# A change to a kernel

A Trainium2 kernel in raw Bass. Each change is traced through the code before it is run; then its result is given, and at the end why.

## The inputs

From the reference program:

~~~python
D_MODEL = 1024
BATCH = 1
SEQ = 256
DEPTH = 2
N_MIXERS = 2
N_CONV = (DEPTH + 1) // 2
N_ATTN = DEPTH // 2
CONV_WIDTH = 31
N_HEADS = 8
HEAD_DIM = D_MODEL // (2 * N_HEADS)
V_DIM = 2 * HEAD_DIM
Q_BLOCK = 128
NUM_BUCKETS = 32
MAX_EXACT = NUM_BUCKETS // 2
MAX_DISTANCE = 128
D_FF = int(math.ceil(8 * D_MODEL / 3 / 256) * 256)
PLE_DIM = 256
EPS = 1e-6
DEPTH_2 = 1
CHUNK = 64
SGU_BLOCK = 128
D_A = 1024
A_GROUPS = 8
A_GROUP_DIM = D_A // A_GROUPS
D_B = 1024
POOL_WINDOWS = (2, 4, 8, 16)
B_GROUPS = len(POOL_WINDOWS)
B_GROUP_DIM = D_B // B_GROUPS
D_C = 1024
CONV_WIDTH_2 = 3
N_BRANCH = 3
SPLIT_SIZES = (D_A, D_A, D_A, D_B, D_B, D_C, D_C, D_C, D_C, N_BRANCH * D_MODEL)
N_IN = sum(SPLIT_SIZES)
SPLIT_OFFSETS = tuple(int(o) for o in np.cumsum(SPLIT_SIZES)[:-1])
RMS_EPS = 1e-6
LN_EPS = 1e-5
_drawn_inputs = setup_inputs
def setup_inputs(seed=0):
    out = dict(first_inputs(seed))
    for name, value in second_inputs(seed + 1).items():
        if name != "x":
            out[name + "_2"] = value
    return out
def setup_inputs(seed=0):
    import zlib
    import numpy as np
    out = dict(_drawn_inputs(seed))
    spreads = {}
    factors = {'conv_b_pw1': 3.064,
     'conv_ln_b': 3.394,
     'attn_q_norm_g': 2.681,
     'attn_k_norm_g': 2.743,
     'attn_lambda_k2': 4.135,
     'ple_norm_g': 5.14,
     'sgu_ln_g_2': 8.0,
     'sgu_ln_b_2': 48.807,
     'sgu_b_2': 8.0,
     'pool_b_2': 8.0,
     'pool_scale_2': 3.62,
     'conv_b_2': 50.073,
     'attn_lambda_k1': 2.856}
    for name, (base, spread) in spreads.items():
        noise = np.random.default_rng([zlib.crc32(name.encode()), seed]).standard_normal(out[name].shape)
        drawn = base * np.exp(spread * noise) if base else spread * noise
        out[name] = __import__('jax').numpy.asarray(drawn.astype(out[name].dtype))
    for name, factor in factors.items():
        out[name] = (out[name] * factor).astype(out[name].dtype)
    return out
~~~

## The kernel

This version passes the check below. Parts that the changes do not touch are left out, as marked.

~~~python
import math
from contextlib import ExitStack
import numpy as np
import concourse.bass as bass
from concourse import mybir
F32 = mybir.dt.float32
F32R = mybir.dt.float32r
I32 = mybir.dt.int32
ALU = mybir.AluOpType
ACT = mybir.ActivationFunctionType
AX = mybir.AxisListType.X
P = 128
SEQ, D = 256, 1024
TT = SEQ // P
KB = D // P
# ... lines 16 to 18 left out
HEADS = 8
HD = 64
NBUCKET = 32
EPS = 1e-6
LN_EPS_2 = 1e-5
LAMBDA_INIT = 0.8 - 0.6 * math.exp(-0.3)
NEG = -1e30
WINDOWS = (2, 4, 8, 16)
HALF = 2048
# ... lines 28 to 33 stand in the diff
          ("wout", 4)]
G, NPIECE = {}, 0
for _name, _n in STREAM:
    G[_name] = NPIECE
# ... lines 38 to 50 left out
POOL_LO = (*range(2, 11), G["ffn0"] + 34, G["ffn1"] + 34)
PW_AT = {f: q for q, f in enumerate(PW_ORDER)}
# ... lines 53 to 58 stand in the diff
        def sb(name, shape, dt=F32):
            return ctx.enter_context(nc.sbuf_tensor(name, shape, dt))
# ... lines 61 to 66 left out
        x_hi = sb("x_hi", [P, KB, SEQ], F32R)
        x_lo = sb("x_lo", [P, KB, SEQ], F32R)
        z_hi = sb("z_hi", [P, KB, SEQ], F32R)
        z_lo = sb("z_lo", [P, KB, SEQ], F32R)
# ... lines 71 to 73 left out
        st = sb("st", [P, 96])
        st2 = sb("st2", [P, 64])
# ... lines 76 to 79 left out
        bias_row = sb("bias_row", [HEADS, 384])
# ... lines 81 to 104 left out
        row_b2 = view(8432, D)
        p_t0 = view(9456, 2, SEQ)
# ... lines 107 to 122 left out
        qk_v, qk_tmp = view(7168, 16), view(7184, 16)
# ... lines 124 to 160 left out
        def S(name):
            if name not in ev:
                ev[name] = sem(name)
            return ev[name]
# ... lines 165 to 169 left out
        def col(name, i=0, n=1):
            return prm[:, PCOL[name] + i:PCOL[name] + i + n]
# ... lines 172 to 176 left out
        def _(sp):
            for t in range(TT):
                sp.dma_start(h[:, t, :], x_tok[t * P:(t + 1) * P, :]).then_inc(S(f"ld_h{t}"), 16)
# ... lines 180 to 185 stand in the diff
                sp.dma_start(out[t * P:(t + 1) * P, :], av[:, t, :]).then_inc(S("stored"), 16)
            sp.wait_ge(S("stored"), 16 * TT)
        def bcast(src, i, n=1):
            return bass.AP(src.tensor, i * D, [[0, P], [D, n], [1, D]]) if n > 1 else \
                bass.AP(src.tensor, i * D, [[0, P], [1, D]])
        @block.tensor
        def _(pe):
# ... lines 193 to 198 left out
            def end(key, b, ins, piece=None, release=None):
                if release is None:
                    frees[b] += 1
                    release = (bank_free[b], frees[b])
# ... lines 203 to 214 left out
            def tok(ap, k, t):
                return ap[:, k, t * P:(t + 1) * P]
# ... lines 217 to 223 stand in the diff
                    for t in range(TT):
                        b = t
                        if ready:
                            ready(a, t)
# ... lines 228 to 233 stand in the diff
                        if a == 1:
                            end((key, t), b, ins, g0 + 1 if t == 1 else None, release(t) if release else None)
                        elif t == 1:
                            ins.then_inc(w_used, 1)
                        for step in hooks.get((a, t), ()):
                            step()
                    if a == 0 and between:
                        between()
            def transpose_job(key, src, wait, gain, direct=False):
# ... lines 243 to 254 left out
            def h_release(m, n):
                return lambda t: (S("h_done"), 4 * m + 2 * n + t + 1)
            def h_job(m, n, t):
                transpose_job((m, n, t), h[:, t, n * 512:(n + 1) * 512], (S("h_done"), 4 * m + 2 * n + t + 1), True,
                              m in DIRECT)
            def h_jobs(m, n):
                for t in range(TT):
                    h_job(m, n, t)
            def ready_from(m):
                def ready(a, t):
# ... lines 265 to 280 left out
            def feature_piece(key, g, b, release=None, ready=None):
                lo_ready(pe, g)
                begin(b)
                for c in range(2):
                    for k in range(KB):
                        if ready and c == 0 and k % 4 == 0:
                            ready(k // 4)
                        w = slice(k * 256 + c * P, k * 256 + (c + 1) * P)
                        ins = mm3(banks[b][:, c * SEQ:(c + 1) * SEQ], w_hi[:, g % SPLIT, w], w_lo[:, g % SPLIT, w],
# ... lines 290 to 296 stand in the diff
                    n = job_no[("hid", layer, i)] = len(job_no)
                    b = 2 + n % 2
# ... lines 299 to 332 left out
                for i in range(GU):
                    token_chunk(("gu", layer, i), g0 + gu_at(i), x_hi, x_lo, ready=ready_from(m) if i == 0 else None,
                                release=lambda t: (S("hidden"), 2 * (GU * layer + i) + t + 1),
                                between=(lambda: hidden_job(i - 1)) if i else None,
                                hooks=later(m, 1) if i == 0 else {})
# ... lines 338 to 340 left out
            def ple(layer, m):
                g0 = G[f"ple{layer}"]
# ... lines 343 to 361 left out
            def pw1(f):
                q = PW_AT[f]
                feature_piece(("pw1", f), G["pw1"] + q, (0, 1, 4, 7)[q % 4], (S("u"), q + 1),
                              ready=(lambda n: wait_job(("x", n, 0), ("x", n, 1))) if q == 0 else None)
# ... lines 366 to 375 left out
            def mean_of(f, first=False, last=False):
                if first:
                    begin(0)
                if f < CONV_PE:
                    pe.wait_ge(S("conv"), f + 1)
                else:
                    pe.wait_ge(S("conv_pe"), f - CONV_PE + 1)
# ... lines 383 to 400 stand in the diff
            for f in range(KB):
                pe.wait_ge(S("y_sq"), f // 2 + 1)
                ins = pe.matmul(banks[7][:, 0:SEQ], inv_d, sq[:, f, :], start=f == 0, stop=f == KB - 1)
# ... lines 404 to 412 stand in the diff
            def logits(hd):
                def go():
# ... lines 415 to 422 left out
            def group_logits(hd):
                def go():
                    hg = hd // 4
                    wait_job(("qk", hg, 0, 0), ("qk", hg, 0, 1), ("qk", hg, 1, 0), ("qk", hg, 1, 1))
# ... lines 427 to 461 left out
            token_chunk(("q", 1), g + 4, x_hi, x_lo,
                        hooks={(0, 1): [qk_jobs(0, 0)], (1, 0): [qk_jobs(0, 1)], (1, 1): [group_logits(0), logits(1)]})
            token_chunk(("k", 1), g + 6, x_hi, x_lo,
                        hooks={(0, 0): [logits(2)], (0, 1): [weights(0)], (1, 0): [logits(3)]})
            token_chunk(("v", 0), g + 8, x_hi, x_lo, release=lambda t: (S("v_copied"), t + 1),
                        hooks={(0, 0): [weights(1)], (0, 1): [qk_jobs(1, 0)], (1, 0): [weights(2)]})
            token_chunk(("v", 1), g + 10, x_hi, x_lo, release=lambda t: (S("v_copied"), t + 3),
                        hooks={(0, 0): [qk_jobs(1, 1)], (0, 1): [group_logits(4), logits(5)],
# ... lines 470 to 482 left out
            for name in ("av", "au"):
                for n in range(2):
                    token_chunk((name, n), G[name] + 2 * n, x_hi, x_lo,
                                ready=ready_from(5) if name == "av" and n == 0 else None,
                                hooks=later(5, 1) if name == "av" and n == 0 else {})
# ... lines 488 to 555 left out
            for n in range(2):
                token_chunk(("wb", n), G["wb"] + 2 * n, z_hi, z_lo, ready=job_ready("yb") if n == 0 else None,
                            hooks={(0, 0): [y_jobs("yb", au, 1)]} if n == 0 else {})
# ... lines 559 to 568 left out
            for n in range(2):
                token_chunk(("wout", n), G["wout"] + 2 * n, x_hi, x_lo, ready=job_ready("merged") if n == 0 else None,
                            hooks={(0, 0): [y_jobs("merged", merged, 1)]} if n == 0 else {},
                            release=h_release(6, n))
        def take(eng, key):
            s, v, b, _ = filled[key]
            eng.wait_ge(s, v)
            return banks[b], bank_free[b]
# ... lines 577 to 579 left out
        def _(pool):
            n = [0]
            def link(ins):
                n[0] += 1
                ins.then_inc(pool_step, 1)
                pool.wait_ge(pool_step, n[0])
# ... lines 586 to 598 left out
            pool.tensor_tensor(st2[:, 48:50], st2[:, 60:62], st2[:, 56:58], ALU.pow).then_inc(S("x_r"), 1)
            def build_taps(i):
                at = PCOL["dw_q"] + ROUNDS * QUADS * i
                pool.tensor_tensor(taps_of[:, i, :, :, :].rearrange("p q j c -> p (q j) c"),
                                   lanes.unsqueeze(1).to_broadcast([P, ROUNDS * QUADS, LANE]),
                                   prm[:, at:at + ROUNDS * QUADS].unsqueeze(2).to_broadcast([P, ROUNDS * QUADS, LANE]),
                                   ALU.mult).then_inc(S("taps_built"), 1)
            def low(g):
                pool.wait_ge(hi_done, g + 1)
                pool.tensor_tensor(w_lo[:, g % SPLIT, :], raw[:, g % RAW, :], w_hi[:, g % SPLIT, :].bitcast(F32),
                                   ALU.subtract).then_inc(S("lo_pool"), 1)
# ... lines 610 to 633 stand in the diff
                .then_inc(S("ld_toep"), 16)
# ... lines 635 to 640 stand in the diff
            low(G["ffn1"] + 34)
            pool.wait_ge(S("ld_sgu"), 32)
# ... lines 643 to 647 left out
            pool.dma_start(pool_row, bcast(rows, 3, 2)).then_inc(S("ld_pool"), 16)
# ... lines 649 to 651 left out
            pool.dma_start(final_row, bcast(rows, 5)).then_inc(S("ld_final"), 16)
            for t in range(TT):
# ... lines 654 to 656 left out
                pool.tensor_tensor(st2[:, 12 + t:13 + t], st2[:, 58 + t:59 + t], st2[:, 56:57], ALU.pow).then_inc(S("out_r"), 1)
        @block.scalar
        def _(act):
            fed = [0]
            def feed(to):
                while fed[0] <= min(to, NPIECE - 1):
                    g = fed[0]
                    act.wait_ge(raw_loaded[g % RAW], 16 * (g // RAW + 1))
                    if g >= SPLIT:
                        act.wait_ge(w_used, g - SPLIT + 1)
                    act.activation(w_hi[:, g % SPLIT, :], raw[:, g % RAW, :], ACT.Copy).then_inc(hi_done, 1)
                    fed[0] += 1
            def ahead(g):
                feed(g + SPLIT - 1)
            tables = [0]
            def table(func):
                c = 10 + tables[0]
                tables[0] += 1
                act.activation(st[:, c:c + 1], ident[:, 0:1], func)
            def split_hi(key, dst, k0, w):
                freed(act, ("tr",) + key)
                src = stage[:, job_no[key] % 2, :].rearrange("p (k c) -> p k c", k=4)
                act.activation(dst[:, k0:k0 + 4, w], src, ACT.Copy).then_inc(S("t_hi"), 1)
# ... lines 680 to 692 stand in the diff
                    if 4 * m + 2 * n >= 2:
                        act.wait_ge(S("h_ss"), 4 * m + 2 * n + t - 1)
                    act.activation((junk if m < 6 else junk_f)[:, t * 512:(t + 1) * 512], h[:, t, n * 512:(n + 1) * 512],
                                   ACT.Square, accum_out=st[:, 4 * (m % 2) + 2 * n + t:4 * (m % 2) + 2 * n + t + 1]) \
                       .then_inc(S("h_ss"), 1)
            def plain_hi(key, dst, k0, w):
                bank, _ = take(act, ("tr",) + key)
                src = bank[:, :].rearrange("p (k c) -> p k c", k=4)
                act.activation(dst[:, k0:k0 + 4, w], src, ACT.Copy).then_inc(S("t_hi"), 1)
            def ffn(layer, m, gname):
                g0 = G[f"ffn{layer}"]
                def hidden_hi(i):
                    bank, _ = take(act, ("tr", "hid", layer, i))
                    k0 = (2 * i) % KB
                    act.activation(z_hi[:, k0:k0 + 2, :], bank[:, :].rearrange("p (k s) -> p k s", k=2),
                                   ACT.Copy).then_inc(S("t_hi"), 1)
                for i in range(GU):
# ... lines 710 to 716 left out
                    for t in range(TT):
                        bank, _ = take(act, (("gu", layer, i), t))
                        if i:
                            act.wait_ge(S("hidden"), 2 * (GU * layer + i - 1) + t + 1)
                        act.activation(silu_t[:, t, :], bank[:, 0:256], ACT.Silu,
                                       scale=st2[:, 2 * m + t:2 * m + t + 1]).then_inc(S("silu"), 1)
                        if i == 0 and t == 0:
                            ahead(g + 1)
                    if i >= 2 and i % 2 == 0:
                        ahead(g0 + down_at(i // 2 - 1))
# ... lines 727 to 736 stand in the diff
                g0 = G[f"ple{layer}"]
                for n in range(2):
                    ahead(g0 + 2 * n)
# ... lines 740 to 743 left out
                    for t in range(TT):
# ... lines 745 to 749 left out
                        act.activation(gate_t[:, t, :], bank[:, :], ACT.Sigmoid,
                                       scale=st2[:, 2 * m + t:2 * m + t + 1]).then_inc(free, 1)
                h_stats(m + 1, 1)
                h_split(m + 1, 1)
            def p_split(layer):
                act.wait_ge(S(f"ld_p{layer}"), 16)
                act.activation(z_hi[:, KB - 2:KB, :], p_t1[:, :, :] if layer else p_t0, ACT.Copy).then_inc(S("p_hi"), 1)
            def proj_copy(layer):
                for t in range(TT):
                    for n in range(2):
                        bank, free = take(act, ("proj", layer, t, n))
                        act.activation(pp[:, t, n * 512:(n + 1) * 512], bank[:, :], ACT.Copy).then_inc(free, 1)
# ... lines 762 to 768 left out
            act.activation(x_s[:, 0, :], h[:, 0, :], ACT.Copy, scale=st2[:, 48:49]).then_inc(S("x_scaled"), 1)
            act.dma_start(p_t0, p_feat[0]).then_inc(S("ld_p0"), 16)
            act.dma_start(p_t1[:, :, :], p_feat[1]).then_inc(S("ld_p1"), 16)
            feed(0)
# ... lines 773 to 778 stand in the diff
                if q >= 2:
                    act.wait_ge(S("u"), q - 1)
                act.activation(sig[:, q % 2, :], bank[:, SEQ:2 * SEQ], ACT.Sigmoid, bias=col("b_g", f)).then_inc(S("sig"), 1)
            def conv_out(f):
                bank, _ = take(act, ("conv", f))
                act.activation(y[:, f, :], bank[:, 0:SEQ], ACT.Identity, bias=col("dw_b", f)).then_inc(S("conv_pe"), 1)
            act.wait_ge(S("consts"), 4)
            def store(f):
                act.wait_ge(S("u"), PW_AT[f] + 1)
                act.dma_start(u_scr[f - CONV_PE], u_pad[:, slot[f], :]).then_inc(S("u_out"), 16)
            def spread(f):
                i = f - CONV_PE
                act.wait_ge(S("u_out"), 16 * (i + 1))
                if i >= 3:
                    take(act, ("conv", f - 3))
                for t0 in range(4):
                    act.dma_start(u_rows[i % 3][t0 * LANE:(t0 + 1) * LANE, :, :],
                                  bass.AP(u_scr.tensor, i * P * PADDED + t0, [[PADDED, LANE], [LANE * PADDED, QUADS], [1, SPREAD]])) \
                       .then_inc(S(f"ld_u{i % 3}"), 16)
# ... lines 798 to 827 stand in the diff
                act.wait_ge(S("centred"), f + 1)
                act.activation(sq[:, 2 * f:2 * f + 2, :], y[:, 2 * f:2 * f + 2, :], ACT.Square).then_inc(S("y_sq"), 1)
            for t, n_ in ((0, 0), (0, 1)):
                bank, free = take(act, ("proj", 0, t, n_))
                act.activation(pp[:, t, n_ * 512:(n_ + 1) * 512], bank[:, :], ACT.Copy).then_inc(free, 1)
            for f in range(KB):
                act.wait_ge(S("scaled"), f // 2 + 1)
                act.activation(v_f[:, f, :], y[:, f, :], ACT.Silu, scale=col("ln_g", f), bias=col("ln_b", f)) \
                   .then_inc(S("v_act"), 1)
                if f % 2:
                    if f == KB - 1:
# ... lines 839 to 844 stand in the diff
            ahead(G["pw2"] + 2)
            ahead(G["pw2"] + 3)
# ... lines 847 to 851 left out
            ple(0, 1)
            ahead(G["qkv"])
# ... lines 854 to 860 stand in the diff
            def qk_evac(hg, i):
                for t in range(TT):
                    bank, free = take(act, (("qk"[i], hg), t))
                    if hg:
                        freed(act, ("tr", "qk", 0, i, t))
                    act.activation(qk_t[:, i, t, :], bank[:, :], ACT.Copy, scale=st2[:, 4 + t:5 + t]).then_inc(free, 1)
                for t in range(TT):
                    freed(act, (("qk"[i], hg), t))
                    if 2 * hg + i:
                        act.wait_ge(S("qk_ss"), 4 * hg + 2 * i + t - 1)
                    act.activation(sq_t[:, t, :], qk_t[:, i, t, :], ACT.Square).then_inc(S("qk_sq"), 1)
            def qk_features(hg, i):
                for t in range(TT):
# ... lines 874 to 876 left out
                    act.activation((q_f, k_f)[i][:, :, t * P:(t + 1) * P],
                                   bank[:, :].rearrange("p (j s) -> p j s", j=4), ACT.Copy,
                                   scale=st[:, 92 + i:93 + i]).then_inc(free, 1)
# ... lines 880 to 886 left out
            def weights(hd):
                bank, free = take(act, ("tr", "w", hd))
                act.activation(w_f[hd], bank[:, 0:384], ACT.Copy).then_inc(S("w_copied"), 1)
# ... lines 890 to 894 left out
            def o_squares(pair):
                freed(act, ("pv", pair))
                for j in range(4):
                    t, hd, n_ = j // 2, 2 * pair + j % 2, 4 * pair + j
                    if n_ >= 2:
                        act.wait_ge(S("o_ss"), n_ - 1)
                    act.activation(sq_o[:, j % 2, :], oo[:, t, hd * P:(hd + 1) * P], ACT.Square,
                                   accum_out=st[:, 48 + 8 * (hd // 4) + 4 * t + hd % 4:
                                                49 + 8 * (hd // 4) + 4 * t + hd % 4]).then_inc(S("o_ss"), 1)
            def o_hi(n):
                for t in range(TT):
# ... lines 906 to 912 stand in the diff
            feed(g + 6)
            qk_features(0, 0)
            feed(g + 7)
            qk_features(0, 1)
            qk_evac(1, 0)
            feed(g + 8)
# ... lines 919 to 982 left out
            for n in range(2):
# ... lines 984 to 988 left out
                for t in range(TT):
                    bank, free = take(act, (("ga", n), t))
                    act.activation(gate[:, t, n * 512:(n + 1) * 512], bank[:, :], ACT.Sigmoid,
                                   scale=st2[:, 10 + t:11 + t]).then_inc(free, 1)
# ... lines 993 to 1058 left out
        def _(dve):
            fed = [0]
            n = [0]
            def link(ins):
                n[0] += 1
                ins.then_inc(dve_step, 1)
                dve.wait_ge(dve_step, n[0])
            def feed(to):
                while fed[0] <= min(to, NPIECE - 1):
                    g = fed[0]
                    fed[0] += 1
                    if g in POOL_LO:
                        continue
                    dve.wait_ge(hi_done, g + 1)
                    dve.tensor_tensor(w_lo[:, g % SPLIT, :], raw[:, g % RAW, :], w_hi[:, g % SPLIT, :].bitcast(F32),
                                      ALU.subtract).then_inc(lo_done, 1)
            def ahead(g):
                feed(g + SPLIT - 1)
            def rsqrt(src, v, yy, tmp, scale, eps, done, fill={}):
                if not isinstance(src, list):
                    src, v, yy, tmp = [src], [v], [yy], [tmp]
                ts, tt, stt = dve.tensor_scalar, dve.tensor_tensor, dve.scalar_tensor_tensor
                steps = [lambda i: ts(v[i], src[i], scale, eps, ALU.mult, ALU.add),
                         lambda i: ts(yy[i].bitcast(I32), v[i].bitcast(I32), 1, None, ALU.logical_shift_right),
                         lambda i: ts(yy[i].bitcast(I32), yy[i].bitcast(I32), -1.0, float(0x5F3759DF), ALU.mult, ALU.add)]
                steps += [lambda i: tt(tmp[i], yy[i], yy[i], ALU.mult),
                          lambda i: stt(out=tmp[i], in0=v[i], scalar=-0.5, in1=tmp[i], op0=ALU.mult, op1=ALU.mult),
                          lambda i: stt(out=yy[i], in0=tmp[i], scalar=1.5, in1=yy[i], op0=ALU.add, op1=ALU.mult)] * 3
                at = [0] * len(src)
                for j, step in enumerate(steps):
                    for i in range(len(src)):
                        if j:
                            dve.wait_ge(dve_step, at[i])
                        ins = step(i)
                        if j == len(steps) - 1 and i == len(src) - 1:
                            ins.then_inc(done, 1)
                        else:
                            n[0] += 1
                            at[i] = n[0]
                            ins.then_inc(dve_step, 1)
                    if j in fill:
                        fill[j]()
                if len(src) > 1:
                    dve.wait_ge(dve_step, n[0])
# ... lines 1103 to 1113 left out
            def split_lo(key, hi, lo, k0, w):
                s = job_no[key] % 2
                hi_count[0] += 1
                split_count[0] += 1
                stage_read[s] = split_count[0]
                dve.wait_ge(S("t_hi"), hi_count[0])
                dve.tensor_tensor(lo[:, k0:k0 + 4, w], stage[:, s, :].rearrange("p (k c) -> p k c", k=4),
                                  hi[:, k0:k0 + 4, w].bitcast(F32), ALU.subtract).then_inc(S("x_split"), 1)
            def scaled_lo(m, n, t, gname):
# ... lines 1123 to 1125 left out
                dve.wait_ge(S("t_hi"), hi_count[0])
                for k in range(4):
                    w = slice(t * P, (t + 1) * P)
                    ins = dve.scalar_tensor_tensor(out=x_lo[:, 4 * n + k, w], in0=bank[:, k * P:(k + 1) * P],
                                                   scalar=col(gname, 4 * n + k), in1=x_hi[:, 4 * n + k, w].bitcast(F32),
                                                   op0=ALU.mult, op1=ALU.subtract)
                ins.then_inc(S("x_split"), 1)
# ... lines 1133 to 1139 stand in the diff
                c = 4 * (m % 2)
                link(dve.tensor_tensor(st[:, 8:10], st[:, c:c + 2], st[:, c + 2:c + 4], ALU.add))
                c = slice(2 * m, 2 * m + 2)
                rsqrt(st[:, 8:10], st2[:, 60:62], st2[:, c], st2[:, 62:64], 1.0 / D, EPS, S("r_done"),
                      fill)
            def h_split_factor(m, gname):
                h_factor(m, {9: lambda: h_split(m, 1, gname)})
            def plain_lo(key, hi, lo, k0, w):
                bank, free = take(dve, ("tr",) + key)
                hi_count[0] += 1
                dve.wait_ge(S("t_hi"), hi_count[0])
                dve.tensor_tensor(lo[:, k0:k0 + 4, w], bank[:, :].rearrange("p (k c) -> p k c", k=4),
                                  hi[:, k0:k0 + 4, w].bitcast(F32), ALU.subtract).then_inc(free, 1)
            def ffn(layer, m, gname):
                g0 = G[f"ffn{layer}"]
# ... lines 1155 to 1162 left out
                for i in range(GU):
# ... lines 1164 to 1176 left out
                    if i >= 2 and i % 2 == 0:
                        ahead(g0 + down_at(i // 2 - 1))
                        ahead(g0 + down_at(i // 2 - 1) + 1)
                hidden_lo(GU - 1)
                ahead(g0 + 32)
                add_h(("ffn", layer, 0, 0), 0, 0)
                add_h(("ffn", layer, 0, 1), 0, 1)
                scaled_lo(m + 1, 0, 0, gname)
# ... lines 1185 to 1190 stand in the diff
            def add_h(key, n, t):
                bank, free = take(dve, key)
                hs = h[:, t, n * 512:(n + 1) * 512]
                dve.tensor_tensor(hs, hs, bank[:, :], ALU.add).then_inc(S("h_done"), 1)
            def ple(layer, m, gname):
                g0 = G[f"ple{layer}"]
# ... lines 1197 to 1210 left out
            def p_split(layer):
                dve.wait_ge(S("p_hi"), layer + 1)
                dve.tensor_tensor(z_lo[:, KB - 2:KB, :], p_t1[:, :, :] if layer else p_t0, z_hi[:, KB - 2:KB, :].bitcast(F32),
                                  ALU.subtract).then_inc(S("p_split"), 1)
# ... lines 1215 to 1219 left out
            dve.tensor_scalar(x_s[:, 1, :], h[:, 1, :], st2[:, 49:50], None, ALU.mult).then_inc(S("x_scaled_1"), 1)
# ... lines 1221 to 1231 left out
            def gated(f):
                q = PW_AT[f]
                bank, free = take(dve, ("pw1", f))
                dve.wait_ge(S("sig"), q + 1)
                if f == CONV_PE + 3:
                    dve.wait_ge(S("u_out"), 16)
                dve.scalar_tensor_tensor(out=u_pad[:, slot[f], TAPS - 1:TAPS - 1 + SEQ], in0=bank[:, 0:SEQ], scalar=col("b_a", f),
                                         in1=sig[:, q % 2, :], op0=ALU.add, op1=ALU.mult).then_inc(S("u"), 1)
            def taps_on_vector(f, side):
                last = [0, 0]
                dve.wait_ge(S("u"), PW_AT[f] + 1)
                if f:
                    dve.wait_ge(S("conv"), f)
                sums = (banks[6][:, 0:SEQ], banks[6][:, SEQ:2 * SEQ])
                for tap in range(TAPS):
                    if tap in side:
                        side[tap]()
                    c, shifted, w = tap % 2, u_pad[:, slot[f], tap:tap + SEQ], col("dw_w", f * TAPS + tap)
                    if tap == 0:
                        ins = dve.tensor_scalar(sums[0], shifted, w, col("dw_b", f), ALU.mult, ALU.add)
                    elif tap == 1:
                        ins = dve.tensor_scalar(sums[1], shifted, w, None, ALU.mult)
                    else:
                        dve.wait_ge(dve_step, last[c])
                        ins = dve.scalar_tensor_tensor(out=y_odd[:, f % 2, :] if tap == TAPS - 2 else sums[c], in0=shifted, scalar=w, in1=sums[c],
                                                       op0=ALU.mult, op1=ALU.add)
                    n[0] += 1
                    ins.then_inc(dve_step, 1)
                    last[c] = n[0]
                dve.wait_ge(dve_step, n[0])
                dve.tensor_tensor(y[:, f, :], sums[0], y_odd[:, f % 2, :], ALU.add).then_inc(S("conv"), 1)
            bank, free = take(dve, "bias")
            dve.tensor_copy(bias_row[:, 0:SEQ], bank[0:HEADS, 0:SEQ]).then_inc(free, 1)
            freed(dve, "bias")
# ... lines 1266 to 1275 stand in the diff
            for i in range(4):
                k = slice(2 * i, 2 * i + 2)
                dve.tensor_tensor(y[:, k, :], y[:, k, :], bank[:, 0:SEQ].unsqueeze(1).to_broadcast([P, 2, SEQ]),
                                  ALU.subtract).then_inc(S("centred"), 1)
            feed(9)
# ... lines 1281 to 1289 left out
            def v_split(i):
# ... lines 1291 to 1293 left out
                dve.tensor_tensor(z_lo[:, k, :], v_f[:, k, :], z_hi[:, k, :].bitcast(F32), ALU.subtract) \
                   .then_inc(S("v_split"), 1)
# ... lines 1296 to 1298 left out
            v_split(0)
            scaled(3)
# ... lines 1301 to 1311 stand in the diff
            for t in range(TT):
                add_h((("pw2", 1), t), 1, t)
            ahead(G["pw2"] + 3)
# ... lines 1315 to 1318 left out
            dve.tensor_reduce(st[:, 88:90], lam_t[:, 0:4:2, :], AX, ALU.add).then_inc(S("lam_sum"), 1)
            dve.tensor_scalar(st[:, 92:93], col("q_g"), HD ** -0.5, None, ALU.mult).then_inc(S("attn_small"), 1)
            dve.tensor_scalar(st[:, 93:94], col("k_g"), 1.0, None, ALU.mult).then_inc(S("attn_small"), 1)
            dve.tensor_scalar(st[:, 95:96], col("sub_g"), 1.0 - LAMBDA_INIT, None, ALU.mult).then_inc(S("attn_small"), 1)
            ple(0, 1, "attn_g")
            ahead(G["qkv"])
            dve.wait_ge(S("lam_exp"), 1)
            link(dve.tensor_tensor(st[:, 94:95], st[:, 91:92], st[:, 90:91], ALU.subtract))
# ... lines 1327 to 1338 stand in the diff
                dve.wait_ge(S("qk_r"), 2 * hg + i + 1)
                for t in range(TT):
                    v = qk_t[:, i, t, :].rearrange("p (g d) -> p g d", d=HD)
                    c = 16 + 16 * i + 8 * t
                    dve.tensor_tensor(v, v, st2[:, c:c + 8].unsqueeze(2).to_broadcast([P, 8, HD]), ALU.mult) \
                       .then_inc(S("qk_normed"), 1)
            def masked(hd):
# ... lines 1346 to 1348 left out
                for c in range(2):
                    bank, _ = take(dve, ("lg", hd, c))
# ... lines 1351 to 1354 left out
            def mix(hd):
# ... lines 1356 to 1364 left out
                dve.scalar_tensor_tensor(out=wt[:, p, SEQ:384], in0=v[:, 2 * SEQ + P:768],
                                         scalar=st2[:, 52 + 2 * p:53 + 2 * p], in1=v[:, 2 * SEQ:2 * SEQ + P],
                                         op0=ALU.mult, op1=ALU.add).then_inc(S("w_mix"), 1)
            def o_evac(pair):
                bank, free = take(dve, ("pv", pair))
                dve.tensor_tensor(oo[:, :, 2 * pair * P:(2 * pair + 2) * P].rearrange("p t (h d) -> p t h d", h=2),
                                  bank[:, :].rearrange("p (t h d) -> p t h d", t=TT, h=2),
# ... lines 1372 to 1380 stand in the diff
                    f = st2[:, 16 + 8 * n_ + 4 * t:20 + 8 * n_ + 4 * t]
                    dve.tensor_tensor(v, v, f.unsqueeze(2).to_broadcast([P, 4, P]), ALU.mult).then_inc(S("o_normed"), 1)
            def o_split(n_):
                for t in range(TT):
                    bank, free = take(dve, ("tr", "o", n_, t))
                    hi_count[0] += 1
                    dve.wait_ge(S("t_hi"), hi_count[0])
                    k, c = slice(4 * n_, 4 * n_ + 4), slice(t * P, (t + 1) * P)
                    dve.scalar_tensor_tensor(out=z_lo[:, k, c], in0=bank[:, :].rearrange("p (k c) -> p k c", k=4),
# ... lines 1390 to 1396 stand in the diff
            dve.wait_ge(S("ld_toep"), 32)
            masked(0)
            masked(1)
# ... lines 1400 to 1411 stand in the diff
            masked(4)
            masked(5)
# ... lines 1414 to 1430 left out
            ahead(G["wo"] + 1)
            for t in range(TT):
# ... lines 1433 to 1441 stand in the diff
            ahead(G["av"] + 3)
            for n_ in range(2):
                for t in range(TT):
                    freed(dve, (("av", n_), t))
            link(dve.tensor_tensor(st[:, 20:22], st[:, 16:20:2], st[:, 17:20:2], ALU.add))
            dve.tensor_scalar(st[:, 20:22], st[:, 20:22], -1.0 / D, None, ALU.mult).then_inc(S("v_mean"), 1)
# ... lines 1448 to 1468 left out
            for n_ in range(2):
                for t in range(TT):
                    bank, free = take(dve, ("mixed", t, n_))
                    freed(dve, (("au", n_), t))
                    for j in range(4):
                        gi = 4 * n_ + j
                        c = slice(gi * P, (gi + 1) * P)
                        ins = dve.scalar_tensor_tensor(out=au[:, t, c], in0=bank[:, j * P:(j + 1) * P],
# ... lines 1477 to 1619 left out
    pw1 = a["conv_w_pw1"][0]
# ... lines 1621 to 1626 left out
        g0 = G[f"ffn{l}"]
# ... lines 1628 to 1633 left out
    qkv = a["attn_w_qkv"][0]
# ... lines 1635 to 1692 left out
    toep = nc.dram_tensor("toep", (HEADS, P, 384), F32).ap()
# ... lines 1694 to 1698 left out
~~~

## The check

Each version is built for the chip and then run in the instruction-level simulator with its race detector on. The run must end, and the outputs must be finite and agree with the reference within bounds. A version can fail by a data race, a semaphore race, a deadlock, NaN or inf, wrong values, a read of memory that it has not written, or a refusal by the build. The simulator fills memory that was never written with NaN and refuses most reads of bytes that still belong to an earlier tile.

## Change 1, to the kernel above

~~~diff
--- before.py
+++ after.py
@@ -28,6 +28,7 @@
 RAW, SPLIT = 4, 3
 GU = DFF // 256
 DIRECT = (1, 4)
+BY_TILE = (2, 5)
 STREAM = [("pw1", 8), ("proj0", 1), ("pw2", 4), ("ffn0", 33), ("ple0", 4), ("qkv", 12), ("proj1", 1),
           ("wo", 4), ("ffn1", 33), ("ple1", 4), ("av", 4), ("au", 4), ("az", 4), ("ga", 4), ("wa", 4),
           ("bp", 4), ("bz", 4), ("poolw", 1), ("gb", 4), ("wb", 4), ("cc", 16), ("gc", 4), ("wc", 4),
@@ -53,6 +54,7 @@
 PADDED = 288
 LANE, QUADS, ROUNDS = 32, 4, 8
 SPREAD = 4 * (ROUNDS - 1) + SEQ
+HELD_PIECE = 13
 def build(nc, ws, x_tok, p_feat, par, rows, lam_rows, rel, onehot, sgu_w, pool_m, toep, u_scr, out):
     ctx = ExitStack()
     with ctx:
@@ -180,6 +182,8 @@
             for g in range(NPIECE):
                 if g >= RAW:
                     lo_ready(sp, g - RAW)
+                if g == HELD_PIECE:
+                    sp.wait_ge(S("ld_u0"), 128)
                 sp.dma_start(raw[:, g % RAW, :], ws[g]).then_inc(raw_loaded[g % RAW], 16)
             for t in range(TT):
                 sp.wait_ge(S(f"out_ready_{t}"), 1)
@@ -217,7 +221,7 @@
             def wait_job(*keys):
                 for key in keys:
                     pe.wait_ge(*jobs[key])
-            def token_chunk(key, g0, a_hi, a_lo, ready=None, between=None, release=None, hooks={}):
+            def token_chunk(key, g0, a_hi, a_lo, ready=None, between=None, release=None, hooks={}, each=None):
                 for a in range(2):
                     lo_ready(pe, g0 + a)
                     s = (g0 + a) % SPLIT
@@ -228,6 +232,8 @@
                         if a == 0:
                             begin(b)
                         for k in range(4):
+                            if each and t == 0:
+                                each(4 * a + k)
                             c = slice(k * 512, (k + 1) * 512)
                             ins = mm3(banks[b][:, :], tok(a_hi, 4 * a + k, t), tok(a_lo, 4 * a + k, t),
                                       w_hi[:, s, c], w_lo[:, s, c], a == 0 and k == 0, a == 1 and k == 3)
@@ -290,7 +296,9 @@
                                   x_hi[:, k, :], x_lo[:, k, :], k == 0, k == KB - 1)
                 end(key, b, ins, g, release)
             def later(m, n):
-                return {(0, t): [lambda t=t: h_job(m, n, t)] for t in range(TT)}
+                if m in DIRECT or m in BY_TILE:
+                    return {(0, t): [lambda t=t: h_job(m, n, t)] for t in range(TT)}
+                return {(0, 0): [lambda: h_jobs(m, n)]}
             def ffn(layer, m):
                 g0 = G[f"ffn{layer}"]
                 def hidden_job(i):
@@ -383,18 +391,17 @@
                 ins = pe.matmul(banks[0][:, 0:SEQ], inv_d, y[:, f, :], start=first, stop=last)
                 if last:
                     end("mean", 0, ins, release=(S("centred"), 4))
-            for f in (0, 4, 1, 5):
+            for f in (0, 4, 1, 5, 2, 6):
                 pw1(f)
             conv_taps(4)
-            for f in (2, 6):
-                pw1(f)
+            pw1(3)
+            pw1(7)
             conv_taps(5)
-            for f in (3, 7):
-                pw1(f)
             conv_taps(6)
-            for f in (0, 4, 1, 5, 2, 6):
+            for f in (0, 4, 1, 5, 2):
                 mean_of(f, first=f == 0)
             conv_taps(7)
+            mean_of(6)
             mean_of(3)
             mean_of(7, last=True)
             begin(7)
@@ -404,9 +411,10 @@
             end("var", 7, ins, release=(S("y_r"), 1))
             projection(0, G["proj0"], (1, 4, 5, 6))
             keep_warm(32, 7)
-            def z_ready(a, t):
-                pe.wait_ge(S("v_split"), 2 * a + 2)
-            token_chunk(("pw2", 0), G["pw2"], z_hi, z_lo, ready=z_ready, release=h_release(0, 0))
+            def z_ready(k):
+                if k % 2 == 0:
+                    pe.wait_ge(S("v_split"), k // 2 + 1)
+            token_chunk(("pw2", 0), G["pw2"], z_hi, z_lo, each=z_ready, release=h_release(0, 0))
             token_chunk(("pw2", 1), G["pw2"] + 2, z_hi, z_lo, between=lambda: h_jobs(0, 0), release=h_release(0, 1))
             ffn(0, 0)
             ple(0, 1)
@@ -610,24 +618,29 @@
             pool.wait_ge(S("ld_par"), 16)
             pool.wait_ge(S("lanes"), 1)
             build_taps(0)
-            low(2)
-            low(3)
             build_taps(1)
-            low(4)
+            for g in range(2, 6):
+                low(g)
+            pool.wait_ge(S("p_hi"), 1)
+            pool.tensor_tensor(z_lo[:, KB - 2:KB, :], p_t0, z_hi[:, KB - 2:KB, :].bitcast(F32), ALU.subtract) \
+                .then_inc(S("p_split"), 1)
+            pool.dma_start(row_b2, bcast(rows, 0)).then_inc(S("ld_b2"), 16)
+            low(6)
             build_taps(2)
-            low(5)
+            low(7)
             build_taps(3)
-            for g in range(6, 11):
+            for g in range(8, 11):
                 low(g)
-            pool.dma_start(row_b2, bcast(rows, 0)).then_inc(S("ld_b2"), 16)
-            pool.wait_ge(S("bias_row"), 2)
-            pool.dma_start(toep, bias_row[:, :].unsqueeze(1).to_broadcast([HEADS, P, 384])).then_inc(S("toep_out"), 16)
             pool.wait_ge(S("ld_b2"), 16)
-            pool.wait_ge(S("v_split"), 4)
+            pool.wait_ge(S("x_scaled_1"), 1)
+            pool.wait_ge(S("x_scaled"), 1)
             for n_ in range(2):
                 for t in range(TT):
                     c = slice(n_ * 512, (n_ + 1) * 512)
                     pool.tensor_tensor(h[:, t, c], h[:, t, c], row_b2[:, c], ALU.add).then_inc(S("h_biased"), 1)
+            pool.wait_ge(S("bias_row"), 2)
+            pool.wait_ge(S("ld_u0"), 128)
+            pool.dma_start(toep, bias_row[:, :].unsqueeze(1).to_broadcast([HEADS, P, 384])).then_inc(S("toep_out"), 16)
             pool.wait_ge(S("h_done"), 4)
             pool.wait_ge(S("toep_out"), 16)
             pool.dma_start(toep_t[:, :, 0:SEQ], bass.AP(toep.tensor, P - 1, [[383, P], [P * 384, HEADS], [1, SEQ]])) \
@@ -635,6 +648,11 @@
             pool.dma_start(toep_t[:, :, SEQ:384], bass.AP(toep.tensor, 2 * P - 1, [[383, P], [P * 384, HEADS], [1, P]])) \
                 .then_inc(S("ld_toep"), 16)
             low(G["ffn0"] + 34)
+            for n_ in range(2):
+                pool.wait_ge(S("o_ss"), 8 * n_ + 8)
+                c = slice(16 + 8 * n_, 24 + 8 * n_)
+                link(pool.tensor_scalar(st2[:, c], st[:, 48 + 8 * n_:56 + 8 * n_], 1.0 / P, EPS, ALU.mult, ALU.add))
+                pool.tensor_tensor(st2[:, c], st2[:, c], st2[:, 56:57].to_broadcast([P, 8]), ALU.pow).then_inc(S("o_r"), 1)
             pool.wait_ge(S("h_done"), 16)
             pool.dma_start(ln_row, bcast(rows, 1, 2)).then_inc(S("ld_sgu"), 16)
             pool.dma_start(sgu_t, sgu_w).then_inc(S("ld_sgu"), 16)
@@ -680,13 +698,12 @@
             def h_split(m, n):
                 for t in range(TT):
                     split_hi((m, n, t), x_hi, 4 * n, slice(t * P, (t + 1) * P))
-            def scaled_hi(m, n, gname):
-                for t in range(TT):
-                    bank, _ = take(act, ("tr", m, n, t))
-                    for k in range(4):
-                        ins = act.activation(x_hi[:, 4 * n + k, t * P:(t + 1) * P], bank[:, k * P:(k + 1) * P], ACT.Copy,
-                                             scale=col(gname, 4 * n + k))
-                    ins.then_inc(S("t_hi"), 1)
+            def scaled_hi(m, n, t, gname):
+                bank, _ = take(act, ("tr", m, n, t))
+                for k in range(4):
+                    ins = act.activation(x_hi[:, 4 * n + k, t * P:(t + 1) * P], bank[:, k * P:(k + 1) * P], ACT.Copy,
+                                         scale=col(gname, 4 * n + k))
+                ins.then_inc(S("t_hi"), 1)
             def h_stats(m, n):
                 for t in range(TT):
                     act.wait_ge(S("h_done"), 4 * m + 2 * n + t + 1)
@@ -727,10 +744,13 @@
                         ahead(g0 + down_at(i // 2 - 1) + 1)
                 hidden_hi(GU - 1)
                 ahead(g0 + 32)
-                scaled_hi(m + 1, 0, gname)
+                scaled_hi(m + 1, 0, 0, gname)
+                scaled_hi(m + 1, 0, 1, gname)
+                feed(g0 + 35)
                 h_stats(m + 1, 0)
+                scaled_hi(m + 1, 1, 0, gname)
                 h_stats(m + 1, 1)
-                scaled_hi(m + 1, 1, gname)
+                scaled_hi(m + 1, 1, 1, gname)
                 table(ACT.Sigmoid)
             gates = [0]
             def ple(layer, m):
@@ -773,6 +793,7 @@
             h_split("x", 0)
             h_split("x", 1)
             feed(2)
+            table(ACT.Sigmoid)
             def sigmoid(f):
                 q = PW_AT[f]
                 bank, _ = take(act, ("pw1", f))
@@ -798,30 +819,30 @@
             sigmoid(0)
             feed(3)
             sigmoid(4)
+            store(4)
             feed(4)
-            store(4)
+            spread(4)
             p_split(0)
-            spread(4)
             sigmoid(1)
             feed(5)
             sigmoid(5)
+            store(5)
             feed(6)
-            store(5)
-            conv_out(4)
             spread(5)
             sigmoid(2)
             feed(7)
             sigmoid(6)
+            store(6)
             feed(8)
-            store(6)
-            conv_out(5)
             spread(6)
+            conv_out(4)
             sigmoid(3)
             feed(9)
             sigmoid(7)
             store(7)
             feed(10)
             spread(7)
+            conv_out(5)
             conv_out(6)
             conv_out(7)
             for f in range(4):
@@ -839,6 +860,7 @@
                         take(act, ("proj", 0, 1, 1))
                     act.wait_ge(S("v_act"), f + 1)
                     act.activation(z_hi[:, f - 1:f + 1, :], v_f[:, f - 1:f + 1, :], ACT.Copy).then_inc(S("v_hi"), 1)
+            feed(G["pw2"] + 2)
             for t, n_ in ((1, 0), (1, 1)):
                 bank, free = take(act, ("proj", 0, t, n_))
                 act.activation(pp[:, t, n_ * 512:(n_ + 1) * 512], bank[:, :], ACT.Copy).then_inc(free, 1)
@@ -854,7 +876,6 @@
             act.wait_ge(S("lam_sum"), 1)
             act.activation(st[:, 90:92], st[:, 88:90], ACT.Exp).then_inc(S("lam_exp"), 1)
             p_split(1)
-            feed(G["qkv"] + 3)
             act.wait_ge(S("r_done"), 3)
             act.wait_ge(S("attn_small"), 3)
             g = G["qkv"]
@@ -906,7 +927,6 @@
                     bank, _ = take(act, ("tr", "o", n, t))
                     act.activation(z_hi[:, 4 * n:4 * n + 4, t * P:(t + 1) * P], bank[:, :].rearrange("p (k c) -> p k c", k=4),
                                    ACT.Copy, scale=st[:, 95:96]).then_inc(S("t_hi"), 1)
-            feed(g + 3)
             qk_evac(0, 0)
             feed(g + 5)
             qk_evac(0, 1)
@@ -1133,7 +1153,9 @@
             def h_split(m, n, gname):
                 for t in range(TT):
                     gain_block((m, n, t), col(gname, 4 * n, 4))
-                for t in range(TT):
+                    if n and m in BY_TILE:
+                        split_lo((m, n, t), x_hi, x_lo, 4 * n, slice(t * P, (t + 1) * P))
+                for t in range(0 if n and m in BY_TILE else TT):
                     split_lo((m, n, t), x_hi, x_lo, 4 * n, slice(t * P, (t + 1) * P))
             def h_factor(m, fill={}):
                 dve.wait_ge(S("h_ss"), 4 * m + 4)
@@ -1185,6 +1207,7 @@
                 add_h(("ffn", layer, 1, 0), 1, 0)
                 scaled_lo(m + 1, 0, 1, gname)
                 add_h(("ffn", layer, 1, 1), 1, 1)
+                feed(g0 + 35)
                 scaled_lo(m + 1, 1, 0, gname)
                 scaled_lo(m + 1, 1, 1, gname)
                 h_factor(m + 1)
@@ -1266,10 +1289,10 @@
             dve.tensor_scalar(bias_row[:, 0:1], bias_row[:, 0:1], 1.0, None, ALU.mult).then_inc(S("bias_row"), 1)
             dve.memset(bias_row[:, SEQ:384], NEG).then_inc(S("bias_row"), 1)
             gated(0)
-            taps_on_vector(0, {12: lambda: gated(4), 20: lambda: p_split(0), 26: lambda: gated(1)})
-            taps_on_vector(1, {6: lambda: gated(5), 30: lambda: gated(2)})
-            taps_on_vector(2, {12: lambda: gated(6), 30: lambda: gated(3)})
-            taps_on_vector(3, {13: lambda: gated(7)})
+            taps_on_vector(0, {13: lambda: gated(4), 27: lambda: gated(1)})
+            taps_on_vector(1, {6: lambda: gated(5), 20: lambda: gated(2)})
+            taps_on_vector(2, {2: lambda: gated(6), 25: lambda: gated(3)})
+            taps_on_vector(3, {6: lambda: gated(7)})
             bank, free = take(dve, "mean")
             dve.wait_ge(S("conv_pe"), KB - CONV_PE)
             dve.wait_ge(S("conv"), CONV_PE)
@@ -1301,11 +1324,10 @@
             v_split(1)
             v_split(2)
             v_split(3)
-            feed(G["pw2"] + 2)
+            ahead(G["pw2"] + 1)
             dve.wait_ge(S("h_biased"), 2)
-            add_h((("pw2", 0), 0), 0, 0)
-            feed(G["pw2"] + 3)
-            add_h((("pw2", 0), 1), 0, 1)
+            for t in range(TT):
+                add_h((("pw2", 0), t), 0, t)
             ahead(G["pw2"] + 2)
             h_split(0, 0, "ffn_g0")
             dve.wait_ge(S("h_biased"), 4)
@@ -1327,12 +1349,13 @@
             link(dve.tensor_scalar(st[:, 94:95], st[:, 94:95], -LAMBDA_INIT, None, ALU.add))
             p_split(1)
             g = G["qkv"]
-            def qk_norm(hg, i):
+            def qk_sums(hg, i):
                 for t in range(TT):
                     dve.wait_ge(S("qk_sq"), 4 * hg + 2 * i + t + 1)
                     c = 16 + 16 * i + 8 * t
                     dve.tensor_reduce(st[:, c:c + 8], sq_t[:, t, :].rearrange("p (g d) -> p g d", d=HD), AX, ALU.add) \
                        .then_inc(S("qk_ss"), 1)
+            def qk_norm(hg, i):
                 dve.wait_ge(S("qk_ss"), 4 * hg + 2 * i + 2)
                 c = 16 + 16 * i
                 rsqrt(st[:, c:c + 16], qk_v, st2[:, c:c + 16], qk_tmp, 1.0 / HD, EPS, S("qk_r"))
@@ -1372,9 +1395,6 @@
                                   rec[:, 2 * pair:2 * pair + 2, 0:4:2].rearrange("p h t -> p t h").unsqueeze(3)
                                   .to_broadcast([P, TT, 2, P]), ALU.mult).then_inc(free, 1)
             def o_norm(n_):
-                dve.wait_ge(S("o_ss"), 8 * n_ + 8)
-                c = slice(48 + 8 * n_, 56 + 8 * n_)
-                rsqrt(st[:, c], qk_v[:, 0:8], st2[:, 16 + 8 * n_:24 + 8 * n_], qk_tmp[:, 0:8], 1.0 / P, EPS, S("o_r"))
                 dve.wait_ge(S("o_r"), n_ + 1)
                 for t in range(TT):
                     v = oo[:, t, n_ * 512:(n_ + 1) * 512].rearrange("p (g d) -> p g d", d=P)
@@ -1390,7 +1410,10 @@
                                              scalar=st[:, 95:96], in1=z_hi[:, k, c].bitcast(F32), op0=ALU.mult,
                                              op1=ALU.subtract).then_inc(free, 1)
             feed(g + 4)
+            qk_sums(0, 0)
             qk_norm(0, 0)
+            feed(g + 5)
+            qk_sums(0, 1)
             feed(g + 6)
             qk_norm(0, 1)
             feed(g + 7)
@@ -1400,12 +1423,14 @@
             feed(g + 8)
             mix(0)
             masked(2)
+            qk_sums(1, 0)
             qk_norm(1, 0)
             mix(1)
             feed(g + 9)
             masked(3)
             mix(2)
             feed(g + 10)
+            qk_sums(1, 1)
             qk_norm(1, 1)
             feed(g + 11)
             mix(3)
@@ -1433,9 +1458,9 @@
                 add_h((("wo", 0), t), 0, t)
             ahead(G["wo"] + 2)
             h_split(3, 0, "ffn_g1")
+            for t in range(TT):
+                add_h((("wo", 1), t), 1, t)
             ahead(G["wo"] + 3)
-            for t in range(TT):
-                add_h((("wo", 1), t), 1, t)
             h_split_factor(3, "ffn_g1")
             ffn(1, 3, "ple_g1")
             ple(1, 4, "norm_g2")
~~~

### Trace

1. The hunks in order.
 - Constants: `BY_TILE = (2, 5)`, `HELD_PIECE = 13`.
 - SP: before piece 13, `sp.wait_ge(S("ld_u0"), 128)`.
 - PE: `token_chunk` gains `each`; `later` batches both tiles for m outside DIRECT and BY_TILE; the pw1, conv and mean order changes; `z_ready` becomes per k.
 - Pool: reordered `low`; takes over the layer-0 `p_split`; `row_b2` load and bias add move earlier; toep store moves later behind `ld_u0`; `o_r` pow is new.
 - ACT: `scaled_hi` per tile; `feed` moves; a `table(ACT.Sigmoid)`; `store`, `spread` and `conv_out` reordered.
 - DVE: `h_split` per tile for BY_TILE; `feed(g0 + 35)`; side slots move; pw2 feeds move; `qk_sums` split out; `o_norm` loses its rsqrt.

2. `ld_u0` reaching 128. `spread(f)` issues four DMAs of 16 on `ld_u{i % 3}`. With i = f - CONV_PE and CONV_PE = 4 (`gated` has `f == CONV_PE + 3` for f = 7), i = 0 and i = 3 both use `ld_u0`, so the total is 64 + 64 = 128. The wait is met only after spread(7). Does spread(7) need piece 13 or later? On ACT it follows feed(10). It also does `take(act, ("conv", 4))`, so conv_taps(4) must end on PE. Pieces 11 and 12 load without the new wait. No piece from 13 on is needed there. The hold closes if feeds 0 to 10 do.

3. PE order against the split ring. G["pw1"] = 0, pieces 0 to 7; proj0 = 8; pw2 = 9 to 12; ffn0 = 13. PW_ORDER is left out, but the sequence 0,4,1,5,2,6,3,7 agrees with ACT's sigmoid order, so q = 0..7. pw1 for q uses banks (0,1,4,7)[q % 4]. The new PE order does q = 0..5, conv 4, q = 6, 7, conv 5. Is there a cycle? pw1(2) at q = 4 needs u >= 1 for bank 0; its release is `(S("u"), q + 1)`. q = 5 needs u >= 2, thus gated(4), which runs at tap 13 of taps_on_vector(0). gated(4) needs sigmoid(4), which precedes any conv dependency. Feed(4) and feed(5) on ACT wait w_used for pieces 1 and 2, both consumed by PE early. Closed.

4. ACT walk. sigmoid(0), feed(3), sigmoid(4), store(4) waits u >= 2, feed(4), spread(4), p_split(0), sigmoid(1), feed(5), sigmoid(5), store(5) waits u of q=3 → 4, feed(6), spread(5), sigmoid(2), feed(7), sigmoid(6), store(6), feed(8), spread(6), then conv_out(4).
 - feed(6) needs w_used 4: pieces 0..3 used by PE, which is pw1(5). Fine.
 - sigmoid(2) needs piece 4: hi by feed(4), lo by Pool `low(4)`.
 - feed(8) needs w_used 6, pw1(6) done: bank 1 needs u >= 2, met.
 - feed(9) needs w_used 7, pw1(3). It follows conv_taps(4) on PE, which needs `ld_u0` 64 and taps_built; bank for conv 4 is in omitted lines. conv_out(4) precedes, so PE's conv 4 must run before; it needs only spread(4) and taps 0. Pass.

5. Pool walk. `low(2..5)` waits hi_done up to 6, ACT feed(5). Then p_hi wait, which ACT gives before feed(5). low(6) wants feed(6), and feed(6) comes after store(5), which needs gated(5) at tap 6 of taps_on_vector(1). build_taps(2) follows low(6), build_taps(3) follows low(7). Does anything before need taps 2? conv_taps(6) only, after pw1(7). low(7) needs feed(7), issued after sigmoid(2); that needs pw1(2), whose piece 4 low comes from `low(4)`. pw1(3) is piece 6, needing `low(6)`; pw1(7) needs `low(7)`. low(8) needs feed(8), which needs gated(6) (store(6)), tap 2 of taps(2). low(10) needs feed(10): ACT after store(7), w_used 8, pw1(7) done. PE pw1(7) needs `low(7)`, bank 7 with u >= 4. All acyclic.

6. conv_taps(5) to (7). conv_out(5) is now after spread(7). spread(7) waits take(conv 4) only, and spread(7)'s store(7) needs gated(7) at tap 6 of taps(3). gated(7) waits u_out 16 for its slot: store(4) complete. Do conv banks collide? If conv 5 and 6 share a bank with conv 4, `begin` waits the release `conv_pe`; conv_out(4) runs early, so conv 5 can proceed; conv 6 waits conv_out(4) or (5), and ACT reaches those after feed(10) and spread(7). ACT waits there for conv 4 only. Even with one bank nothing cycles.

7. mean order. The check in `mean_of` for f = 4 waits conv_pe 1, f = 5 conv_pe 2, f = 6 conv_pe 3, f = 7 conv_pe 4. begin(0) waits bank 0's last release, pw1(2) at q = 4, u >= 5. Bank 0 accumulates across conv_taps(7), which uses another bank. Before, six means incl. 6 ran ahead of conv 7; mean_of(6) after conv_taps(7) needs conv_out(6), already possible. mean_of(2) wants conv 3, from DVE taps(2), with gated(3) at its tap 25 needing sigmoid(3), which needs pw1(3). Met before the means. Note gated(2) at tap 20 of taps(1) needs sigmoid(2) at ACT after spread(5); spread(5) needs only the DMA. Met.

8. The `u` count order. gated order on DVE: 0, 4, 1, 5, 2, 6, 3, 7. sigmoid(q) waits u >= q - 1; for q = 5 that is 4. Consistent. In taps(2), gated(6) at tap 2 needs sigmoid(6), pw1(6), bank 1: available.

9. DVE link values. `taps_on_vector` holds `last[c]` across side calls. The removed p_split increments none of dve_step, so numbering stays.

10. Pool's p_split. Writer of p_t0: `act.dma_start(p_t0...)` with `ld_p0`. Pool waits p_hi >= 1, given by an ACT instruction that itself follows ld_p0 16. Is p_t0 readable by Pool? It is SBUF, ordered through p_hi. Layer 1's DVE p_split increments p_split to 2 later, and DVE waits p_hi >= 2; the increment order is separated by projection(0). ACT's write to z_hi in layer 1 follows far later.
 Then `row_b2` = view(8432, 1024) ends at 9456 where `p_t0` starts: adjacent, disjoint. The old row_b2 load came after low(10). What else occupies 8432..9456? The other views are largely left out; qk_v at 7168 is later. Some early view could lie there, such as one feeding the bias or x jobs; before p_hi, x splits, the bias matmul and two `u` have finished. The lines that decide are left out.

11. Bias add into h. Previously gated by v_split 4. Readers of h before: x_s[:,0] on ACT (`x_scaled`) and x_s[:,1] on DVE (`x_scaled_1`); Pool itself computes the x_r pow from sums whose makers read h earlier. Both readers are waited. Any square of h for the x statistics precedes x_r, which precedes both scalings through st2[:, 48:50]. Pool waits ld_b2 16. The h loads are implied. Then DVE add_h waits h_biased 2 and 4. After the loads the first writer of h is Pool, ordered.

12. toep store. Does bias_row stay intact to the later read? bias_row is its own tensor, written once. `ld_u0` 128 wait: reached. Then h_done 4 as before: pw2 adds wait h_biased, already issued before the toep wait. Closed. The SP hold keeps piece 13 until spread(7); no cycle with Pool.

13. PE `each`: at a = 0, t = 0, k = 0 waits v_split 1, k = 2 waits 2; a = 1 gives 3, 4. t = 1 follows in the same queue. v_split i writes chunks 2i, 2i+1. Correct. ACT `feed(G["pw2"] + 2)` = feed(11): g = 11 waits w_used 9 (piece 8, proj0 consumed). It stands before pp copies of (1,0),(1,1); projection(0) needs banks 1,4,5,6 only, four of them. Its end releases w_used at the matmul, and ACT took ("proj",0,1,1) at f = 7. Closed. DVE `ahead(G["pw2"] + 1)` = feed(12): waits hi_done 13. ACT `ahead(pw2 + 2)` = feed(13) follows; hi of 12 needs w_used 10, piece 9 used by PE at (pw2,0) a = 0, t = 1. PE a = 0 needs v_split 2, and a = 1 needs v_split 4 and lo of 10 (Pool). Piece 11's lo is DVE's, same feed. ACT's printed `ahead(G["pw2"] + 2)` is feed(13), reached after the pp copies; ordering 12 then 13. 13 needs w_used 11 (piece 10), no dependence on DVE's feed(12). Pass.

14. `feed(g0 + 35)`: DVE, after four ffn add_h. ffn0 spans 33 (13..45); g0 + 33..36 is ple0. Piece g0 + 34 is Pool's (skipped). ACT feed(g0 + 35) waits w_used g0 + 33, i.e. pieces through g0 + 32 used: the last down piece. ACT stands between scaled_hi(m+1,0,1) and h_stats. PE needs lo of g0 + 32, fed on both engines by `ahead(g0 + down_at(4))` = feed(g0 + 32); the later `ahead(g0 + 32)` = feed(g0 + 34) waits w_used g0 + 32. PE's transposes for (m+1,0,1) must precede; with m+1 = 1 or 4 in DIRECT, `later` keeps per-tile hooks and h_job(m+1,0,t) needs add_h on DVE. ACT's scaled_hi(0,1) does not need the last piece's final use. DVE: scaled_lo(0,1) precedes add_h (1,1), then feed. Fine. The DVE feed waits hi of g0 + 35, given by ACT before h_stats.
 Then ACT h_stats(m+1,0), scaled_hi(1,0), h_stats(m+1,1), scaled_hi(1,1). h_stats increments `h_ss`; DVE's scaled_lo counts t_hi. scaled_hi(1,1) waits PE transpose only. PE transposes for n = 1 come from ple hooks at a = 0; piece g0 + 33's lo: ACT hi by `ahead(g0 + down_at(4) + 1)` = feed(g0 + 33). DVE's lo: yes. Closed.

15. BY_TILE `h_split`. For n = 1, m = 2 or 5: gain_block(t0), split_lo(t0), gain_block(t1), split_lo(t1). ACT split_hi waits `freed(("tr",)+key)`, t order 0, 1. stage slot = job_no % 2. split_lo waits t_hi for tile 0 while DVE has not yet run gain_block(1): ACT's split_hi for tile 0 needs only gain_block 0. PE's transposes go to their banks independently. For m = 0, 3 the hook becomes one h_jobs at (0,0): both transposes wait h_done for n = 1, each for its own tile, between t = 0 and t = 1 of the GU chunk 0. `ready_from(m)` may wait on jobs of n = 1 at a = 1, recorded by then. DVE h_split_factor places h_split(m,1) at fill step 9; h_factor waits h_ss 4m + 4, from ACT stats. Closed.

16. o_r on Pool. st[:, 48+8n : 56+8n] waits o_ss 8n + 8; o_squares increments once per j, four per pair, so two pairs give 8. Exponent st2[:, 56:57] was used by the earlier printed pow, so it is written. `link` orders the tensor_scalar before pow. Destination st2[16..32]: qk rsqrt results used c = 16..24 for t in i = 0 and 32.. for i = 1. Readers: qk norms on DVE, finished before masked, PV and o_ss 8. For n = 1 columns 24..32, also qk_normed reads, earlier. DVE o_norm waits o_r n + 1 and reads 16 + 8n + 4t. Layout: st 48 + 8*(hd//4) + 4t + hd%4 matches.
 Pool position: after `low(G["ffn0"] + 34)`, before h_done 16 and `low(ffn1 + 34)`. h_done 16 comes after ple0/wo, so o_ss is reached: no cycle.

17. qk_sums split. qk_sums(0,1) runs between qk_norm(0,0) and qk_norm(0,1). ACT qk_evac(0,1) squares wait qk_ss 4hg+2i+t-1 = 1, 2: given by qk_sums(0,0). DVE feed(g+4), qk_sums(0,0), norm, feed(g+5). feed(g+5) needs ACT feed(g+5), which stands after qk_evac(0,0) and waits w_used g + 3; PE token q0,k0 banks: fine, both two banks. On ACT, feed(g+3) removed twice; qk_evac(0,0) takes (q,0), pieces g, g+1, with `ahead(G["qkv"])` = feed(g+2) before. k 0 uses g+2, g+3, fed at feed(g+5) after qk_evac(0,0). DVE has fed up to g+2 by `ahead(qkv)`; then feed(g+4) waits hi_done of g+4, which ACT issues after qk_evac(0,0) with squares. ACT's squares in evac(0,0): for t, 2hg+i = 0, so no qk_ss wait. Good. ACT feed(g+5) waits w_used g+3 (piece g+2). PE needs lo of g+2, done, and the banks freed by qk_evac. w_used for g+3 is not needed. DVE g+3, g+4 lo are fed. qk_evac(0,1) then runs, needing piece g+3's lo: DVE feed(g+4). Its squares wait qk_ss 1: DVE qk_sums(0,0). Closed. qk_sums(1,0) comes before qk_norm(1,0) as originally, and (1,1) likewise. st columns 16.. rewritten after norm reads, ordered by the `dve_step` waits in `rsqrt`.

18. wo tail: `ahead(G["wo"] + 3)` moves after add_h of (wo,1). ahead = feed(wo+5), i.e. ffn1 pieces; wo+4 was fed by ahead(wo+2). (wo,1) uses wo+2, wo+3, already fed. Closed. The ACT `table(ACT.Sigmoid)` uses one more st column: c = 10 + tables. Are columns 16 up reached? Calls visible: one per ffn (2) plus this, plus others left out; st[16..] would be hit from the seventh call, and columns 10 to 15 hold six. The remaining calls are in left-out lines and cannot be counted.

19. Weighing. No printed line gives a cycle, unordered access or wrong index. The riskiest new access is Pool's early bias add into h, closed by the waits on `x_scaled` and `x_scaled_1`; next is the `row_b2` load into a shared view, whose earlier tenants are in left-out lines, and the extra table column. The forecast is a pass, with residual risk of a race at those two places.

Verdict before the run: it passes the check (chance of passing: 72 in 100).

### Result

The version passed the check. It also gave the right result on a Trainium2 chip.

## Why change 1 passed

A near version deadlocked:

~~~text
DeadlockException: Deadlock detected!
simulate(): machine quiescent with 15 timeline(s) still parked — deadlock:
  Core 0: PL waits for ACT, ACT waits for PE, PE waits for PL.
  Core 0: PL is stuck at I-6417 (TensorScalarPtr, kernel.py:653): o_ss (Sem169) is 0 and must be >= 8. ACT I-7065 (Activation, kernel.py:922) would add 1, but comes 130 instructions after I-6865, where ACT is stuck; 15 more instructions would add t
~~~

From that version to this one:

~~~diff
--- before.py
+++ after.py
@@ -648,4 +648,5 @@
             pool.dma_start(toep_t[:, :, SEQ:384], bass.AP(toep.tensor, 2 * P - 1, [[383, P], [P * 384, HEADS], [1, P]])) \
                 .then_inc(S("ld_toep"), 16)
+            low(G["ffn0"] + 34)
             for n_ in range(2):
                 pool.wait_ge(S("o_ss"), 8 * n_ + 8)
@@ -653,5 +654,4 @@
                 link(pool.tensor_scalar(st2[:, c], st[:, 48 + 8 * n_:56 + 8 * n_], 1.0 / P, EPS, ALU.mult, ALU.add))
                 pool.tensor_tensor(st2[:, c], st2[:, c], st2[:, 56:57].to_broadcast([P, 8]), ALU.pow).then_inc(S("o_r"), 1)
-            low(G["ffn0"] + 34)
             pool.wait_ge(S("h_done"), 16)
             pool.dma_start(ln_row, bcast(rows, 1, 2)).then_inc(S("ld_sgu"), 16)
~~~

The change gives Pool the `o_r` work that `o_norm` did on DVE, so Pool's in-order queue now parks at `pool.wait_ge(S("o_ss"), 8 * n_ + 8)`. What keeps it right is `low(G["ffn0"] + 34)` standing ahead of that wait.

From the code, ffn0 starts at piece 13, so `G["ffn0"] + 34` is 47, the second piece of ple0 (46 to 49). It is in `POOL_LO`, so DVE's `feed` skips it and only Pool writes its `w_lo`. The attention squares in `o_squares`, which raise `o_ss`, come on ACT after `ple(0, 1)`, so they need that piece.

The near version had the wait first. Its message shows Pool stuck at the tensor_scalar with `o_ss` 0, needing 8, ACT waiting for PE and PE for Pool. PE is likely at the lo wait of piece 47 in ple0; the message does not name it. The increment of `o_ss` came 130 instructions after ACT's stuck one. Moving `low` up breaks the ring.

The rest holds by the same test: `h_done` 16 behind the block needs the wo adds, later than `o_ss`, and the second round needs `o_ss` 16 from heads 4 to 7, with no Pool `low` needed in between. The deciding rule, in-order queues plus a sole producer, is read from code and message.

The trace in hindsight. The forecast was right. Step 16 decided it: it noted the block stands "after `low(G["ffn0"] + 34)`". It did not say why that position matters: piece 47 has no other producer and PE needs it in ple0 before any `o_ss`. The final step named the bias add as the riskiest place instead.

False details: step 16, "c = 16..24 for t in i = 0"; the rsqrt for i = 0 covers columns 16 to 31, eight for each of two tiles. Step 12, "written once"; `bias_row` takes the copy, an in-place rewrite of column 0 and a memset, all behind `bias_row` 2. Step 16, qk norms "finished before masked": on DVE `masked(0)` to `masked(2)` precede `qk_norm(1, 0)`, and `masked(3)` precedes `qk_norm(1, 1)`; what puts the norms before `o_ss` 8 is that `mix(3)`, which head 3 needs, follows `qk_norm(1, 1)`. Step 6, ACT reaching `conv_out(4)` or (5) "after feed(10) and spread(7)": that is true of `conv_out(5)` only, as `conv_out(4)` stands before `feed(9)`. Step 17, pieces g+2 and g+3 "fed at feed(g+5)": g+2 was already fed by `ahead(G["qkv"])`.

Steps 6 and 7 assume conv banks, step 10 the shared view and step 18 the table columns, from left-out lines. The pass settles the race doubts of steps 10 and 18 for the simulator run; the chip run shows only right output.

To carry over. When a change adds a semaphore wait to an in-order engine queue, list the work behind it on that queue and check that none of it is the only source of data that the awaited increments themselves need.
